# A change to a kernel

A Trainium2 kernel in raw Bass. Each change is traced through the code before it is run; then its result is given, and at the end why.

## The inputs

From the reference program:

~~~python
D_MODEL = 1024
BATCH = 1
SEQ = 1024
DEPTH = 2
N_POOL_LAYERS = DEPTH // 2
N_ATTN_LAYERS = DEPTH - N_POOL_LAYERS
POOL_WINDOWS = (2, 4, 8, 16)
N_POOL_GROUPS = len(POOL_WINDOWS)
POOL_GROUP_WIDTH = D_MODEL // N_POOL_GROUPS
HEAD_DIM = 64
N_HEADS = D_MODEL // HEAD_DIM
Q_BLOCK = 128
ATTN_SCALE = HEAD_DIM ** -0.5
NEG_BIG = -1e30
N_GROUPS = 4
EXPERTS_PER_GROUP = 4
N_EXPERTS = N_GROUPS * EXPERTS_PER_GROUP
TOP_K = 2
D_EXPERT = D_MODEL // 4
EPS = 1e-6
kernel_name = "yoco_pool_fox_hmoe_trunk"
_drawn_inputs = setup_inputs
def setup_inputs(seed: int = 0) -> dict:
    key = jax.random.key(seed)
    ks = jax.random.split(key, 21)
    f32 = jnp.float32
    D = D_MODEL
    HD_ALL = N_HEADS * HEAD_DIM
    GW = POOL_GROUP_WIDTH
    def nrm(k, shape, fan_in):
        return jax.random.normal(k, shape, f32) * fan_in ** -0.5
    def gain(k, shape):
        return 1.0 + 0.02 * jax.random.normal(k, shape, f32)
    return {
        "x": jax.random.normal(ks[0], (BATCH, SEQ, D), f32),
        "mix_norm": gain(ks[1], (DEPTH, D)),
        "ffn_norm": gain(ks[2], (DEPTH, D)),
        "pool_w": nrm(ks[3], (N_POOL_LAYERS, N_POOL_GROUPS, GW, GW), GW),
        "pool_scale": 0.5 + 0.05 * jax.random.normal(ks[4], (N_POOL_LAYERS, D), f32),
        "kv_norm": gain(ks[5], (D,)),
        "w_k": nrm(ks[6], (D, HD_ALL), D),
        "w_v": nrm(ks[7], (D, HD_ALL), D),
        "w_f": nrm(ks[8], (D, N_HEADS), D),
        "b_f": 2.0 + 0.5 * jax.random.normal(ks[9], (N_HEADS,), f32),
        "w_q": nrm(ks[10], (N_ATTN_LAYERS, D, HD_ALL), D),
        "w_o": nrm(ks[11], (N_ATTN_LAYERS, HD_ALL, D), HD_ALL),
        "router_g": nrm(ks[12], (DEPTH, D, N_GROUPS), D),
        "router_g_b": 0.01 * jax.random.normal(ks[13], (DEPTH, N_GROUPS), f32),
        "router_e": nrm(ks[14], (DEPTH, D, N_EXPERTS), D),
        "router_e_b": 0.01 * jax.random.normal(ks[15], (DEPTH, N_EXPERTS), f32),
        "w_gate": nrm(ks[16], (DEPTH, N_EXPERTS, D, D_EXPERT), D),
        "w_up": nrm(ks[17], (DEPTH, N_EXPERTS, D, D_EXPERT), D),
        "w_down": nrm(ks[18], (DEPTH, N_EXPERTS, D_EXPERT, D), D_EXPERT),
        "final_norm": gain(ks[19], (D,)),
    }
def setup_inputs(seed=0):
    import zlib
    import numpy as np
    out = dict(_drawn_inputs(seed))
    spreads = {}
    factors = {'kv_norm': 3.462, 'router_g_b': 4.47, 'router_e_b': 3.584, 'final_norm': 2.836}
    for name, (base, spread) in spreads.items():
        noise = np.random.default_rng([zlib.crc32(name.encode()), seed]).standard_normal(out[name].shape)
        drawn = base * np.exp(spread * noise) if base else spread * noise
        out[name] = __import__('jax').numpy.asarray(drawn.astype(out[name].dtype))
    for name, factor in factors.items():
        out[name] = (out[name] * factor).astype(out[name].dtype)
    return out
~~~

## The kernel

This version passes the check below. Parts that the changes do not touch are left out, as marked.

~~~python
import concourse.bass as bass
from concourse import mybir
F32 = mybir.dt.float32
F32R = mybir.dt.float32r
BF16 = mybir.dt.bfloat16
I32 = mybir.dt.int32
U32 = mybir.dt.uint32
ALU = mybir.AluOpType
ACT = mybir.ActivationFunctionType
AX = mybir.AxisListType
P = 128
S = 1024
D = 1024
T = S // P
K = D // P
HEADS, HD = 16, 64
# ... lines 17 to 19 left out
NE = G * E
FE = 256
KF = FE // P
TOPK = 2
BLOCKS = (TOPK * S + NE * (P - 1)) // P
# ... lines 25 to 28 left out
CH = 2048
# ... lines 30 to 32 left out
def trunk(nc, x, mix_norm, ffn_norm, pool_w, pool_scale, kv_norm, w_k, w_v, w_f, b_f, w_q, w_o,
          router_g, router_g_b, router_e, router_e_b, w_gate, w_up, w_down, final_norm, out):
    start = (nc.sbuf_base + 31) // 32 * 32
    REG = 32768
    R = [start, start + REG, start + 2 * REG]
    RAW0 = start + 3 * REG
    SPL0 = RAW0 + 6 * CH * 4
    SMALL0 = SPL0 + 6 * CH * 4
    small_at = [SMALL0]
    def at(name, shape, dtype, offset):
        return nc.alloc_sbuf_tensor_at(name, shape, dtype, offset=offset)
# ... lines 44 to 48 left out
    def small(name, shape, dtype=F32):
        t = at(name, shape, dtype, small_at[0])
        small_at[0] += size(shape, dtype)
        return t
# ... lines 53 to 60 left out
    w_hi = at("w_hi", [P, 3, CH], F32R, SPL0)
    w_lo = at("w_lo", [P, 3, CH], F32R, SPL0 + 3 * CH * 4)
    ident = small("ident", [P, P])
    ones = small("ones", [P, P])
    before = small("before", [P, P])
    upto = small("upto", [P, P])
# ... lines 67 to 69 left out
    stage = small("stage", [P, 4, 512], F32R)
    sumsq = small("sumsq", [P, T])
    inv = small("inv", [P, T])
    halfneg = small("halfneg", [P, T])
    gain_kv = small("gain_kv", [P, K])
    gain_q = small("gain_q", [P, K])
# ... lines 76 to 82 stand in the diff
    idx_now = small("idx_now", [P, 2], I32)
    idle = small("idle", [P, 1])
    limit = nc.sbuf_usable_end
    assert small_at[0] <= limit, small_at[0] - limit
    h0 = at("h0", [P, T, D], F32, R[0])
    h1 = at("h1", [P, T, D], F32, R[2])
    pool_x = at("pool_x", [P, T, D], F32, R[1])
    (band, band0, band_prev, dT_hi, dT_lo, gain_bc0, scale_bc, idx_row) = pack([
        ("band", [P, 4, P], F32), ("band0", [P, 4, P], F32), ("band_prev", [P, 4, P], F32),
# ... lines 92 to 97 stand in the diff
        m = {}
        def put(specs, offset, lim):
            for (name, shape, dtype), t in zip(specs, pack([(f"{n}_{L}", s, d) for n, s, d in specs], offset, lim)):
# ... lines 101 to 118 stand in the diff
    io4 = small("io4", [P, 4])
    thr = small("thr", [P, T])
    tokid = small("tokid", [P, T])
    assert small_at[0] <= limit, small_at[0] - limit
    hT_hi = at("hT_hi", [P, K, S], F32R, R[1])
    hT_lo = at("hT_lo", [P, K, S], F32R, R[2])
    (q1, q2, k1, k2) = pack([(n, [P, 2, S], F32R) for n in ("q1", "q2", "k1", "k2")], R[1], R[2])
    val = at("val", [P, T, D], F32, R[0])
    o_tok = at("o_tok", [P, T, D], F32, R[2])
    probs = at("probs", [P, 2, S], F32, RAW0 + 2 * CH * 4)
    probsT = at("probsT", [P, 2, S], F32, RAW0 + 3 * CH * 4)
# ... lines 130 to 136 stand in the diff
    ps = nc.alloc_psum_tensor("ps", [P, 8, 512], F32)
    def banks(a, n=1):
        return ps[:, a:a + n, :].rearrange("p b n -> p (b n)")
    xn_d = nc.dram_tensor("xn_d", [S, D], F32)
    y_d = nc.dram_tensor("y_d", [BLOCKS * P, D], F32)
    h_d = nc.dram_tensor("h_d", [S, D], F32)
# ... lines 143 to 146 left out
    def sem(name):
        return nc.alloc_semaphore(name=name)
    consts = sem("consts")
    x_in = [sem(f"x_in{t}") for t in range(T)]
    gains_in = sem("gains_in")
    loaded = [[sem(f"loaded{s}_{q}") for q in range(2)] for s in range(3)]
    hi_done = [sem(f"hi_done{s}") for s in range(3)]
    lo_done = [sem(f"lo_done{s}") for s in range(3)]
    used = [sem(f"used{s}") for s in range(3)]
# ... lines 156 to 158 left out
    sq_done = sem("sq_done")
    inv_done = sem("inv_done")
    dve_step = sem("dve_step")
    pool_step = sem("pool_step")
    act_step = sem("act_step")
    barrier = sem("barrier")
# ... lines 165 to 170 left out
    xn_done = sem("xn_done")
    xn_out = [sem("xn_out0"), sem("xn_out1")]
# ... lines 173 to 190 left out
    act_done = sem("act_done")
    aT_ps = sem("aT_ps")
    aT_hi_done = sem("aT_hi_done")
# ... lines 194 to 203 stand in the diff
    hT_lo_done = sem("hT_lo_done")
    wf_done = sem("wf_done")
# ... lines 206 to 212 stand in the diff
    ones_out = sem("ones_out")
    v_ps = sem("v_ps")
    v_done = sem("v_done")
# ... lines 216 to 237 left out
    PROJ = []
# ... lines 239 to 243 left out
    M_MOE1 = tuple(nxt)
# ... lines 245 to 249 left out
    def load(sp, s, m, par, parts, needed=None):
        sp_wait(sp, lo_done[s], m, -1)
        if needed is not None:
            sp.sem_inc(slot_free, 1)
# ... lines 254 to 266 left out
    def hi(act, s, m, par, gain=None):
        act.wait_ge(loaded[s][par], loaded_value(m, par))
        sp_wait(act, used[s], m, 0)
        src = raw[:, raw_slot(s, par), :]
        if gain is None:
            return act.activation(w_hi[:, s, :], src, ACT.Copy).then_inc(hi_done[s], 1)
        n = CH // K
        for k in range(K):
            ins = act.activation(w_hi[:, s, k * n:(k + 1) * n], src[:, k * n:(k + 1) * n], ACT.Copy,
                                 scale=gain[:, k:k + 1])
        ins.then_inc(hi_done[s], 1)
    def lo(dve, s, m, par, gain=None):
        dve.wait_ge(hi_done[s], m + 1)
        src = raw[:, raw_slot(s, par), :]
        if gain is None:
            return dve.tensor_tensor(w_lo[:, s, :], src, w_hi[:, s, :].bitcast(F32), ALU.subtract)\
                      .then_inc(lo_done[s], 1)
        n = CH // K
        for k in range(K):
            ins = dve.scalar_tensor_tensor(out=w_lo[:, s, k * n:(k + 1) * n], in0=src[:, k * n:(k + 1) * n],
                                           scalar=gain[:, k:k + 1],
                                           in1=w_hi[:, s, k * n:(k + 1) * n].bitcast(F32),
                                           op0=ALU.mult, op1=ALU.subtract)
        ins.then_inc(lo_done[s], 1)
    def three(pe, o, a_hi, a_lo, b_hi, b_lo, first, last):
        pe.matmul(o, a_hi, b_hi, start=first, stop=False)
        pe.matmul(o, a_hi, b_lo, start=False, stop=False)
        return pe.matmul(o, a_lo, b_hi, start=False, stop=last)
    n_barrier = {}
    def meet(eng, key):
        n_barrier[key] = n_barrier.get(key, 0) + 1
        eng.drain().then_inc(barrier, 1)
        eng.wait_ge(barrier, 4 * n_barrier[key])
# ... lines 300 to 322 left out
    def count(eng, *counts):
        eng.drain()
        for sems, n in counts:
            for sm in sems:
                eng.sem_inc(sm, n)
# ... lines 328 to 335 left out
    def bc(ap, shape):
        return ap.to_broadcast(shape)
    block = nc.Block()
    block.__enter__()
    def sp_moe(sp, L):
# ... lines 341 to 356 left out
        def store_y(b, par):
            sp.wait_ge(y_act, L * BLOCKS + b + 1)
            sp.dma_start(y_d[bass.ds(b * P, P), :], m["y"][:, par, :]).then_inc(y_out[par], 16)
# ... lines 360 to 364 left out
        def skip(b):
            for by_parity in loaded:
                for q in range(2):
                    sp.sem_inc(by_parity[q], 32)
            for q in range(2):
                sp.sem_inc(y_out[q], 16)
        def skip_last():
            sp.sem_inc(y_out[0], 32)
            sp.sem_inc(y_out[1], 16)
# ... lines 374 to 377 left out
    def proj_load(sp, i):
        w = (w_v, w_k, w_q[0], w_o[0])[i // 4]
        s, m = PROJ[i]
        c = i % 4
        src = w.rearrange("(p k) n -> p k n", k=K)[:, :, c * 256:(c + 1) * 256]
        load(sp, s, m, m % 2, [src[:, 0:4, :], src[:, 4:8, :]])
    @block.sync
    def _(sp):
        for t in range(T):
            sp.dma_start(h0[:, t, :], x[0, t * P:(t + 1) * P, :]).then_inc(x_in[t], 16)
            if t == 0:
                sp.dma_start(gain_bc0[:, :], mix_norm[0:1, :].partition_broadcast(P)).then_inc(gains_in, 16)
            if t == 2:
                pw = pool_w[0].rearrange("g (c p) d -> p g c d", p=P)
                for j in range(2):
                    dst = raw[:, 0, j * CH // 2:(j + 1) * CH // 2].rearrange("p (g c d) -> p g c d", g=2, c=2)
                    sp.dma_start(dst, pw[:, 2 * j:2 * j + 2, :, :]).then_inc(loaded[0][0], 16)
# ... lines 395 to 401 stand in the diff
        for L in range(2):
            m = moe_mem[L]
            sp.wait_ge(barrier, 4 * (1 if L == 0 else 4))
            for dst, src in ((m["gain"][:, :], ffn_norm[L:L + 1, :].partition_broadcast(P)),
                             (m["wr"][:, :, 0:G], router_g[L].rearrange("(p k) n -> p k n", k=K)),
                             (m["wr"][:, :, G:G + NE], router_e[L].rearrange("(p k) n -> p k n", k=K)),
                             (m["br"][:, 0:G], router_g_b[L:L + 1, :].partition_broadcast(P)),
                             (m["br"][:, G:G + NE], router_e_b[L:L + 1, :].partition_broadcast(P))):
                sp.dma_start(dst, src).then_inc(gains_in, 16)
# ... lines 411 to 422 stand in the diff
                  .then_inc(ones_out, 16)
            for half in range(2):
                cols = slice(512 * half, 512 * half + 512)
                sp.wait_ge(f_lo_done, half + 1)
                for row, j, d in ((66, 0, q2_d), (67, 1, q2_d), (64, 2, k2_d), (65, 3, k2_d)):
                    sp.dma_start(d[:, row, cols], stage[0:HEADS, j, :].bitcast(F32)).then_inc(f_out, 16)
            for i in range(4, 7):
                proj_load(sp, i)
            for c in range(8):
                proj_load(sp, 7 + c)
                for u in range(4):
                    n = 4 * c + u
                    i, par = n // 2 % 8, n % 2
                    half = n % 2
# ... lines 437 to 440 left out
                    sp.dma_start(full[2 * i:2 * i + 2, :, cols].rearrange("h d n -> (h d) n"),
                                 stage[:, 2 * par + jf, :].bitcast(F32)).then_inc(kq_out[par], 16)
                    for z in range(2):
                        sp.dma_start(aug[2 * i + z, 0:HD, cols],
                                     stage[HD * z:HD * z + HD, 2 * par + ja, :].bitcast(F32)).then_inc(kq_out[par], 16)
            proj_load(sp, 15)
            for q in range(2):
# ... lines 448 to 454 stand in the diff
                                 (q1[HD:P, par, :], ql_d[bass.ds(hd, 1), :, :]),
                                 (k1[0:HD, par, :], kh_d[bass.ds(hd, 1), :, :]),
                                 (k1[HD:P, par, :], kh_d[bass.ds(hd, 1), :, :]),
# ... lines 458 to 465 left out
                load_head(hd + 2, 0)
                sp.wait_ge(qk_ps, hd * T + 2 * T)
                load_head(hd + 3, 1)
# ... lines 469 to 475 stand in the diff
            sp.dma_start(out[0, t * P:(t + 1) * P, :], fin_out[:, t % 4, :]).then_inc(out_done[t % 4], 16)
        for q in range(4):
            sp.wait_ge(out_done[q], 16 * T // 4)
# ... lines 479 to 483 left out
    def rsqrt_tile(pool, t):
        n_inv[0] += 1
        pool.wait_ge(sq_done, n_inv[0])
        link(pool, "pool", pool.tensor_scalar(sumsq[:, t:t + 1], sumsq[:, t:t + 1], 1.0 / D, EPS, ALU.mult, ALU.add))
        pool.tensor_tensor(inv[:, t:t + 1], sumsq[:, t:t + 1], halfneg[:, t:t + 1], ALU.pow).then_inc(inv_done, 1)
    def pool_moe(pool, L):
# ... lines 490 to 495 left out
        def gather(b, par):
            if not isinstance(b, int) or b >= 2:
                pool.wait_ge(xT_ps, L * BLOCKS + b - 1)
            sp_wait(pool, idle_done, L * BLOCKS + b, 0)
            pool.tensor_copy(idx_now[:, par:par + 1], m["tok_i"][:, bass.ds(b, 1)]).then_inc(idx_done, 1)
            pool.wait_ge(idx_done, L * BLOCKS + b + 1)
            pool.tensor_tensor(idle[:, :], halfneg[:, 0:1], halfneg[:, 0:1], ALU.add).then_inc(idle_done, 1)
            pool.indirect_dma_start(
                out=m["xg"][:, par, :], out_offset=None, in_=xn_d[:, :],
                in_offset=bass.IndirectOffsetOnAxis(ap=idx_now[:, par:par + 1].bitcast(U32), axis=0),
# ... lines 506 to 508 left out
                gather(b + 1, 1 - par)
        gather(0, 0)
        blocks(pool, L, body, lambda b: count(pool, ((idx_done, idle_done), 2)), lambda: None,
# ... lines 512 to 525 stand in the diff
        pool.memset(ones[:, :], 1.0)
        pool.memset(ident[:, :], 0.0)
# ... lines 528 to 555 left out
        last.then_inc(consts, 1)
        for t in range(T):
# ... lines 558 to 572 stand in the diff
        N = L * BLOCKS
        h = (h0, h1)[L]
        for t in range(T):
            if t:
                act.wait_ge(sq_done, T * (1 + 2 * L) + t)
            act.activation(m["junk"][:, :], h[:, t, :], ACT.Square, accum_out=sumsq[:, t:t + 1]).then_inc(sq_done, 1)
# ... lines 579 to 581 left out
        for j in range(2):
            act.wait_ge(soft_in, 2 * L + j + 1)
            if j == 0:
                act.activation(m["t4"][:, :, :], m["t4"][:, :, :], ACT.Exp).then_inc(soft_out, 1)
            else:
                act.activation(m["e2"][:, :], m["e2"][:, :], ACT.Exp).then_inc(soft_out, 1)
        def xT_hi_(b, par):
            act.wait_ge(xT_ps, N + b + 1)
            if not isinstance(b, int) or b >= 2:
                act.wait_ge(used[1], base[1] + b - 1)
            act.activation(m["xT_hi"][:, par, :], banks(2, 2), ACT.Copy).then_inc(xT_hi_done, 1)
        def aT_hi_(b):
            act.wait_ge(aT_ps, N + b + 1)
            sp_wait(act, used[2], base[2] + b, 0)
            act.activation(m["aT_hi"][:, :], ps[:, 4, 0:FE], ACT.Copy).then_inc(aT_hi_done, 1)
        def y_copy(b, par):
            act.wait_ge(used[2], base[2] + b + 1)
            if not isinstance(b, int) or b >= 2:
                act.wait_ge(y_out[par], y_count(L, b, par))
            act.activation(m["y"][:, par, :], banks(5, 2), ACT.Copy).then_inc(y_act, 1)
        mask = fresh_mask(act, L)
        def body(b, par, first, last):
            def middle():
                act.wait_ge(used[1], base[1] + b + 1)
                if not first:
                    act.wait_ge(act_done, N + b)
                act.activation(m["silu"][:, :], ps[:, par, 0:FE], ACT.Silu).then_inc(silu_done, 1)
# ... lines 609 to 642 left out
    def router_T(act, m, L, t):
        act.wait_ge(rT_ps, T * L + t + 1)
        sp_wait(act, lg_ps, T * L + t, 0)
        act.activation(m["rT"][:, :], banks(2, 2) if t % 2 else banks(0, 2), ACT.Copy).then_inc(rT_done, 1)
    @block.scalar
    def _(act):
        act.dma_start(scale_bc[:, :], pool_scale[0:1, :].partition_broadcast(P)).then_inc(gains_in, 16)
        for t in range(T):
            act.wait_ge(x_in[t], 16)
            act.activation(pool_x[:, t, :], h0[:, t, :], ACT.Square, accum_out=sumsq[:, t:t + 1]).then_inc(sq_done, 1)
        act.wait_ge(pool_w_scaled, 1)
        act.activation(w_hi[:, 0, :], raw[:, 0, :], ACT.Copy).then_inc(hi_done[0], 1)
        for t in range(T):
            act.wait_ge(dT_ps, t + 1)
            if t >= 1:
                act.wait_ge(py_ps, t)
            act.activation(dT_hi[:, :, :].rearrange("p k n -> p (k n)"), banks(2 * (t % 2), 2), ACT.Copy)\
# ... lines 660 to 699 stand in the diff
            if n >= 2:
                act.wait_ge(kq_out[n % 2], 48 * (n // 2))
            elif n == 0:
                act.wait_ge(f_out, 128)
            scale = 1.0 if n < 16 else HD ** -0.5
            act.activation(stage[:, 2 * (n % 2), :], ps[:, n % 4, :], ACT.Copy, scale=scale).then_inc(kq_hi_done, 1)
# ... lines 706 to 710 left out
        def exp_(hd, i):
# ... lines 712 to 718 left out
            act.activation(probs[:, u, 0:n], banks(2 * u, 2)[:, 0:n], ACT.Exp, bias=neg_max[:, q:q + 1],
                           accum_out=row_sum[:, q:q + 1]).then_inc(exp_done, 1)
        def pT_late(hd, i):
            if ORDER[i] >= 4:
# ... lines 723 to 725 left out
                act.activation(probsT[:, i % 2, 512:512 + n], ps[:, 5, 0:n], ACT.Copy).then_inc(pT_act, 1)
# ... lines 727 to 734 left out
        act.wait_ge(lo_done[0], 36)
        act.wait_ge(lo_done[2], 35)
# ... lines 737 to 742 left out
        for t in range(T):
            act.wait_ge(oT_ps, t + 1)
            act.activation(oT_hi[:, :, t * P:(t + 1) * P], banks(2 * (t % 2), 2).rearrange("p (k n) -> p k n", k=K),
                           ACT.Copy).then_inc(oT_hi_done, 1)
# ... lines 747 to 758 stand in the diff
        h = (h0, h1)[L]
        dve.wait_ge(gains_in, 16 * (11 if L == 0 else 16))
        for t in range(T):
            dve.wait_ge(inv_done, T * (1 + 2 * L) + t + 1)
# ... lines 763 to 765 left out
            dve.scalar_tensor_tensor(out=m["xn"][:, t % 2, :], in0=h[:, t, :], scalar=inv[:, t:t + 1],
                                     in1=m["gain"][:, :], op0=ALU.mult, op1=ALU.mult).then_inc(xn_done, 1)
        def do(ins):
            link(dve, "dve", ins)
# ... lines 770 to 788 left out
        dve.sem_inc(soft_in, 1)
# ... lines 790 to 793 left out
        do(dve.scalar_tensor_tensor(out=m["es"][:, :, :], in0=m["o1"][:, :, :], scalar=3 * NEG, in1=m["es"][:, :, :],
                                    op0=ALU.mult, op1=ALU.add))
        first_max(m["es"][:, :, :], m["m2"], m["gi"], m["o2"][:, :, :])
        do(dve.tensor_tensor(m["e2"][:, :], m["m2"][:, :], m["m1"][:, :], ALU.subtract))
        dve.sem_inc(soft_in, 1)
# ... lines 799 to 805 left out
        dve.sem_inc(sel_done, 1)
# ... lines 807 to 824 left out
        do(dve.scalar_tensor_tensor(out=m["pf"][:, :, :], in0=bc(m["base"][:, :].unsqueeze(1), [P, T, NE]),
                                    scalar=float(P), in1=ps[:, 6, 0:P].rearrange("p (t e) -> p t e", t=T),
                                    op0=ALU.mult, op1=ALU.add))
# ... lines 828 to 835 stand in the diff
        do(dve.tensor_tensor(m["slot_of"][:, :, :], bc(iota_p[:, :].unsqueeze(1), [P, 2 * T, P]),
                             bc(m["part"][:, 0, :].unsqueeze(2), [P, 2 * T, P]), ALU.is_equal))
# ... lines 838 to 844 left out
        dve.tensor_copy(m["tok_i"][:, :], ps[:, 6, 256:256 + NB]).then_inc(tok_done, 1)
        def combine_weights():
            dve.wait_ge(soft_out, 2 * L + 1)
            do(dve.tensor_reduce(m["gw"][:, :], m["t4"][:, :, :], AX.X, ALU.add))
            do(dve.reciprocal(m["gw"][:, :], m["gw"][:, :]))
# ... lines 850 to 857 stand in the diff
               .then_inc(xT_lo_done, 1)
        def aT_lo_(b):
# ... lines 860 to 863 left out
        def body(b, par, first, last):
# ... lines 865 to 886 left out
            with dve.Else():
                count(dve, (lo_done[2:3], 1))
        def skip(b):
# ... lines 890 to 909 stand in the diff
            link(dve, "dve", ins)
        dve.wait_ge(consts, 1)
# ... lines 912 to 920 left out
        dve.wait_ge(gains_in, 16 * 6)
# ... lines 922 to 926 left out
        for t in range(T):
            dve.wait_ge(inv_done, t + 1)
            dve.scalar_tensor_tensor(out=pool_x[:, t, :], in0=h0[:, t, :], scalar=inv[:, t:t + 1],
                                     in1=gain_bc0[:, :], op0=ALU.mult, op1=ALU.mult).then_inc(poolx_done, 1)
        dve.wait_ge(hi_done[0], 1)
        dve.tensor_tensor(w_lo[:, 0, :], raw[:, 0, :], w_hi[:, 0, :].bitcast(F32), ALU.subtract).then_inc(lo_done[0], 1)
        for t in range(T):
            dve.wait_ge(dT_hi_done, t + 1)
            dve.tensor_tensor(dT_lo[:, :, :].rearrange("p k n -> p (k n)"), banks(2 * (t % 2), 2),
                              dT_hi[:, :, :].rearrange("p k n -> p (k n)").bitcast(F32), ALU.subtract)\
               .then_inc(dT_lo_done, 1)
# ... lines 938 to 973 stand in the diff
            dve.wait_ge(kq_hi_done, n + 1)
            scale = 1.0 if n < 16 else HD ** -0.5
# ... lines 976 to 990 left out
        def pT_early(hd, i):
            dve.wait_ge(pT_ps, hd * T + i + 1)
            n = min(ORDER[i] + 1, 4) * P
            dve.tensor_copy(probsT[:, i % 2, 0:n], ps[:, 4, 0:n]).then_inc(pT_dve, 1)
        def o_(hd, i):
# ... lines 996 to 999 left out
            dve.tensor_scalar(o_tok[:, ORDER[i], bass.ds(hd * HD, HD)], ps[:, 6 + u, 0:HD], row_inv[:, u:u + 1], None,
                              ALU.mult).then_inc(o_done, 1)
# ... lines 1002 to 1020 left out
        for t in range(T):
            dve.wait_ge(oT_hi_done, t + 1)
            dve.tensor_tensor(oT_lo[:, :, t * P:(t + 1) * P], banks(2 * (t % 2), 2).rearrange("p (k n) -> p k n", k=K),
                              oT_hi[:, :, t * P:(t + 1) * P].bitcast(F32), ALU.subtract).then_inc(oT_lo_done, 1)
        for c in range(4):
            if c == 1:
                lo(dve, *PROJ[15], PROJ[15][1] % 2)
            for t in range(T):
                n = T * c + t
                if c == 0:
                    dve.wait_ge(h_back[t], 16)
                dve.wait_ge(op_ps, n + 1)
# ... lines 1033 to 1047 stand in the diff
            ins = pe.transpose(dst[:, k * P:(k + 1) * P], src[:, k:n * P:n], ident[:, :])
        return ins
    def pe_moe(pe, L):
# ... lines 1051 to 1053 left out
        pe.wait_ge(gains_in, 16 * (11 if L == 0 else 16))
# ... lines 1055 to 1073 left out
        pe.matmul(ps[:, 6, P:P + NE], ones[:, :], m["cum"][:, T, :], start=True, stop=True).then_inc(rank_ps, 1)
# ... lines 1075 to 1083 left out
        def gate_up(b, par, s):
            pe.wait_ge(lo_done[s], base[s] + b + 1)
# ... lines 1086 to 1096 left out
            ins.then_inc(used[s], 1)
# ... lines 1098 to 1101 left out
        def down(b):
            pe.wait_ge(lo_done[2], base[2] + b + 1)
# ... lines 1104 to 1111 left out
            ins.then_inc(used[2], 1)
# ... lines 1113 to 1131 left out
    def _(pe):
# ... lines 1133 to 1147 left out
        for t in range(T):
# ... lines 1149 to 1151 left out
            if t == 0:
                pe.wait_ge(lo_done[0], 1)
# ... lines 1154 to 1160 left out
                                c == 0, c == 1)
            ins.then_inc(py_ps, 1)
            if t == T - 1:
# ... lines 1164 to 1214 stand in the diff
            for r in range(2):
                for half in range(2):
                    n = 4 * c + 2 * r + half
# ... lines 1218 to 1224 stand in the diff
                        ins = three(pe, ps[:, n % 4, :], w_hi[:, s, w], w_lo[:, s, w], hT_hi[:, k, tok],
                                    hT_lo[:, k, tok], k == 0, k == K - 1)
                    ins.then_inc(kq_ps, 1)
            pe.drain().then_inc(used[s], 1)
# ... lines 1229 to 1287 left out
        for c in range(4):
            s, mm = PROJ[12 + c]
            pe.wait_ge(lo_done[s], mm + 1)
            for t in range(T):
# ... lines 1292 to 1296 left out
                for k in range(K):
                    w = slice(k * 256, (k + 1) * 256)
                    ins = three(pe, ps[:, 4 + n % 4, 0:256], oT_hi[:, k, t * P:(t + 1) * P],
                                oT_lo[:, k, t * P:(t + 1) * P], w_hi[:, s, w], w_lo[:, s, w], k == 0, k == K - 1)
                ins.then_inc(op_ps, 1)
# ... lines 1302 to 1308 stand in the diff
def kernel(**inputs):
    import numpy as np
    import concourse.bacc as bacc
# ... lines 1312 to 1322 left out
~~~

## The check

Each version is built for the chip and then run in the instruction-level simulator with its race detector on. The run must end, and the outputs must be finite and agree with the reference within bounds. A version can fail by a data race, a semaphore race, a deadlock, NaN or inf, wrong values, a read of memory that it has not written, or a refusal by the build. The simulator fills memory that was never written with NaN and refuses most reads of bytes that still belong to an earlier tile. The race detector takes semaphore waits and drains, with what follows from them, as order. Queue order serves between TensorE's matmuls and transposes, except in the row-tile case below; on another engine it does not order a compute instruction's write after an earlier compute instruction's read, whatever the distance. It also counts as data races, when nothing orders them, two engines on one PSUM bank and 32-partition quadrant, reads included; two matmuls from different row tiles of one tiling mode into one bank and quadrant; and two Pool instructions in which different Q7 cores both read or both write the same 16 partitions, the cores being counted from each operand's start partition. A wait on an engine's compute instruction covers its earlier compute instructions. Most reads of SBUF or PSUM bytes last written under another tensor's name are refused, padding included.

## Change 1, to the kernel above

~~~diff
--- before.py
+++ after.py
@@ -76,7 +76,7 @@
     wf_raw = small("wf_raw", [P, K, HEADS])
     wf_hi = small("wf_hi", [P, K, HEADS], F32R)
     wf_lo = small("wf_lo", [P, K, HEADS], F32R)
-    bf_bc = small("bf_bc", [P, HEADS])
+    bf_col = small("bf_col", [P, 1])
     neg_max = small("neg_max", [P, 4])
     row_sum = small("row_sum", [P, 4])
     row_inv = small("row_inv", [P, 2])
@@ -92,6 +92,9 @@
         ("dT_hi", [P, K, P], F32R), ("dT_lo", [P, K, P], F32R),
         ("gain_bc0", [P, D], F32), ("scale_bc", [P, D], F32), ("idx_row", [P, P], F32)],
         R[2], R[2] + REG)
+    wt = small("wt", [P, 2, T])
+    pos_i = small("pos_i", [P, 2, T], I32)
+    yg = [at(f"yg{n}", [P, 2, D], F32, SPL0 + slot * CH * 4) for n, slot in enumerate((0, 2, 3, 5))]
     moe_mem = []
     for L in range(2):
         A, B = (R[1], R[2]) if L == 0 else (R[1], R[0])
@@ -101,18 +104,18 @@
                 m[name] = t
         put([("xn", [P, 2, D], F32), ("xg", [P, 2, D], F32), ("xT_hi", [P, 2, D], F32R),
              ("xT_lo", [P, 2, D], F32R)], A, A + REG)
-        put([("yg", [P, 4, D], F32), ("slot_of", [P, 2 * T, P], F32), ("junk", [P, D], F32)], A, A + REG)
+        put([("slot_of", [P, 2 * T, P], F32), ("junk", [P, D], F32)], A, A + REG)
         put([("y", [P, 2, D], F32), ("gain", [P, D], F32), ("rT", [P, D], F32), ("act", [P, FE], F32),
              ("silu", [P, FE], F32), ("aT_hi", [P, FE], F32R), ("aT_lo", [P, FE], F32R),
              ("wr", [P, K, G + NE], F32), ("br", [P, G + NE], F32), ("lg", [P, T, G + NE], F32),
              ("gm", [P, T], F32), ("t4", [P, T, G], F32), ("gi", [P, T], F32), ("og", [P, T, G], F32),
              ("gw", [P, T], F32), ("t16", [P, T, NE], F32), ("es", [P, T, E], F32),
              ("m1", [P, T], F32), ("m2", [P, T], F32), ("o1", [P, T, E], F32), ("o2", [P, T, E], F32),
-             ("e2", [P, T], F32), ("wt", [P, 2, T], F32),
+             ("e2", [P, T], F32),
              ("s1", [P, T, NE], F32), ("s2", [P, T, NE], F32), ("sel", [P, T, NE], F32),
              ("cum", [P, T + 1, NE], F32), ("cmp", [P, NB * NE], F32), ("nb", [P, NE], F32),
              ("end", [P, NE], F32), ("base", [P, NE], F32), ("zero", [P, NE], F32), ("pf", [P, T, NE], F32),
-             ("pos", [P, 2, T], F32), ("pos_i", [P, 2, T], I32), ("part_i", [P, 2, 2 * T], I32),
+             ("pos", [P, 2, T], F32), ("part_i", [P, 2, 2 * T], I32),
              ("part", [P, 2, 2 * T], F32), ("blk_of", [P, 2 * T, NB], F32),
              ("tok_i", [P, NB], I32), ("tab", [P, 3, NB], F32), ("tab_i", [P, 3, NB], I32), ("bit", [P, NB], F32)], B, B + REG)
         moe_mem.append(m)
@@ -130,7 +133,8 @@
     oT_hi = at("oT_hi", [P, K, S], F32R, R[1])
     oT_lo = at("oT_lo", [P, K, S], F32R, R[0])
     xhat = at("xhat", [P, 2, D], F32, RAW0 + 2 * CH * 4)
-    zf = at("zf", [P, 3, T * HEADS], F32, RAW0 + 3 * CH * 4)
+    square = at("square", [P, D], F32, RAW0 + 3 * CH * 4)
+    zf = at("zf", [P, 2, S], F32, RAW0 + 3 * CH * 4)
     fin_gain = at("fin_gain", [P, D], F32, R[1])
     fin_out = at("fin_out", [P, 4, D], F32, R[1] + 4096)
     fin_junk = at("fin_junk", [P, D], F32, R[1] + 5 * 4096)
@@ -194,10 +198,10 @@
     aT_lo_done = sem("aT_lo_done")
     y_act = sem("y_act")
     y_out = [sem("y_out0"), sem("y_out1")]
-    y_back = [sem("y_back0"), sem("y_back1")]
+    y_back = [sem(f"y_back{q}") for q in range(4)]
     y_added = sem("y_added")
     xhat_done = sem("xhat_done")
-    h_spilled = sem("h_spilled")
+    h_spilled = [sem(f"h_spilled{t}") for t in range(T)]
     h_back = [sem(f"h_back{t}") for t in range(T)]
     hT_ps = sem("hT_ps")
     hT_hi_done = sem("hT_hi_done")
@@ -206,7 +210,6 @@
     z_ps = sem("z_ps")
     zf_dve = sem("zf_dve")
     zf_act = sem("zf_act")
-    f_ps = sem("f_ps")
     f_hi_done = sem("f_hi_done")
     f_lo_done = sem("f_lo_done")
     f_out = sem("f_out")
@@ -395,7 +398,7 @@
         sp.dma_start(gain_kv[:, :], kv_norm.rearrange("(p k) -> p k", k=K)).then_inc(gains_in, 16)
         sp.dma_start(gain_q[:, :], mix_norm[1].rearrange("(p k) -> p k", k=K)).then_inc(gains_in, 16)
         sp.dma_start(wf_raw[:, :, :], w_f.rearrange("(p k) n -> p k n", k=K)).then_inc(gains_in, 16)
-        sp.dma_start(bf_bc[:, :], b_f.unsqueeze(0).partition_broadcast(P)).then_inc(gains_in, 16)
+        sp.dma_start(bf_col[0:HEADS, :], b_f.unsqueeze(1)).then_inc(gains_in, 16)
         sp.wait_ge(consts, 1)
         sp.dma_start(y_d[LEAST * P:, :].rearrange("(p b) (c n) -> p (b c) n", p=P, n=P),
                      bc(ones[:, :].unsqueeze(1), [P, (BLOCKS - LEAST) * D // P, P])).then_inc(y_cleared, 16)
@@ -411,12 +414,12 @@
             sp_moe(sp, L)
             if L == 1:
                 break
-            for i in range(3):
-                proj_load(sp, i)
-            sp.wait_ge(y_added, T)
+            proj_load(sp, 0)
             for t in range(T):
-                sp.dma_start(h_d[t * P:(t + 1) * P, :], h0[:, t, :]).then_inc(h_spilled, 16)
-            proj_load(sp, 3)
+                sp.wait_ge(y_added, t + 1)
+                sp.dma_start(h_d[t * P:(t + 1) * P, :], h0[:, t, :]).then_inc(h_spilled[t], 16)
+                if t in (3, 5, 7):
+                    proj_load(sp, (t - 1) // 2)
             for d, row in ((q2_d, HD), (q2_d, HD + 1), (k2_d, HD + 2), (k2_d, HD + 3)):
                 sp.dma_start(d[:, row, :].rearrange("h (c n) -> h c n", n=P),
                              ones[0:HEADS, :].unsqueeze(1).to_broadcast([HEADS, S // P, P]))\
@@ -448,7 +451,6 @@
                 sp.wait_ge(kq_out[q], 48 * 16)
             sp.wait_ge(f_out, 128)
             sp.wait_ge(ones_out, 64)
-            sp.wait_ge(h_spilled, 16 * T)
             sp.wait_ge(barrier, 4 * 2)
             def load_head(hd, par):
                 for dst, src in ((q1[0:HD, par, :], q2_d[bass.ds(hd, 1), 0:HD, :]),
@@ -469,7 +471,7 @@
             for t in range(T):
                 sp.wait_ge(oT_ps, t + 1)
                 sp.dma_start(h1[:, t, :], h_d[t * P:(t + 1) * P, :]).then_inc(h_back[t], 16)
-        sp.wait_ge(barrier, 4 * 5)
+        sp.wait_ge(used[1], M_MOE1[1] + BLOCKS)
         sp.dma_start(fin_gain[:, :], final_norm.unsqueeze(0).partition_broadcast(P)).then_inc(gains_in, 16)
         for t in range(T):
             sp.wait_ge(fin_done, t + 1)
@@ -512,14 +514,20 @@
                lambda: count(pool, ((idx_done, idle_done), 1)))
         pool.wait_ge(y_out[0], 16 * 16 * (L + 1))
         pool.wait_ge(y_out[1], 16 * 15 * (L + 1))
-        for t in range(T):
-            if t >= 2:
-                pool.wait_ge(y_added, T * L + t - 1)
+        def gather_y(t):
+            if t >= 4:
+                pool.wait_ge(y_added, T * L + t - 3)
             for j in range(2):
                 pool.indirect_dma_start(
-                    out=m["yg"][:, 2 * (t % 2) + j, :], out_offset=None, in_=y_d[:, :],
-                    in_offset=bass.IndirectOffsetOnAxis(ap=m["pos_i"][:, j, t:t + 1].bitcast(U32), axis=0),
-                ).then_inc(y_back[t % 2], 16)
+                    out=yg[t % 4][:, j, :], out_offset=None, in_=y_d[:, :],
+                    in_offset=bass.IndirectOffsetOnAxis(ap=pos_i[:, j, t:t + 1].bitcast(U32), axis=0),
+                ).then_inc(y_back[t % 4], 16)
+        for t in range(4):
+            gather_y(t)
+        for t in range(T):
+            if t + 4 < T:
+                gather_y(t + 4)
+            rsqrt_tile(pool, t)
     @block.gpsimd
     def _(pool):
         pool.memset(halfneg[:, :], -0.5)
@@ -558,15 +566,10 @@
             rsqrt_tile(pool, t)
         meet(pool, "pool")
         pool_moe(pool, 0)
-        for t in range(T):
-            rsqrt_tile(pool, t)
         meet(pool, "pool")
         meet(pool, "pool")
         meet(pool, "pool")
         pool_moe(pool, 1)
-        meet(pool, "pool")
-        for t in range(T):
-            rsqrt_tile(pool, t)
     def act_moe(act, L):
         m = moe_mem[L]
         base = M_MOE[L]
@@ -660,40 +663,61 @@
                .then_inc(dT_hi_done, 1)
         meet(act, "act")
         act_moe(act, 0)
-        for t in range(T):
-            act.wait_ge(y_added, t + 1)
+        hi(act, *PROJ[0], PROJ[0][1] % 2, gain_kv)
+        for t in range(T + 2):
+            if t < T:
+                act.wait_ge(y_added, t + 1)
+                if t:
+                    act.wait_ge(sq_done, 2 * T + t)
+                act.activation(square[:, :], h0[:, t, :], ACT.Square, accum_out=sumsq[:, t:t + 1])\
+                   .then_inc(sq_done, 1)
+            if 1 <= t <= T:
+                if t >= 3:
+                    act.wait_ge(hT_ps, t - 2)
+                act.wait_ge(inv_done, 2 * T + t)
+                act.activation(xhat[:, (t - 1) % 2, :], h0[:, t - 1, :], ACT.Copy, scale=inv[:, t - 1:t])\
+                   .then_inc(xhat_done, 1)
             if t >= 2:
                 act.wait_ge(hT_ps, t - 1)
-            act.activation(xhat[:, t % 2, :], h0[:, t, :], ACT.Square, accum_out=sumsq[:, t:t + 1]).then_inc(sq_done, 1)
-            act.wait_ge(inv_done, 2 * T + t + 1)
-            act.wait_ge(sq_done, 2 * T + t + 1)
-            act.activation(xhat[:, t % 2, :], h0[:, t, :], ACT.Copy, scale=inv[:, t:t + 1]).then_inc(xhat_done, 1)
-            act.wait_ge(hT_ps, t + 1)
-            act.wait_ge(y_added, T)
-            act.activation(hT_hi[:, :, t * P:(t + 1) * P], banks(2 * (t % 2), 2).rearrange("p (k n) -> p k n", k=K),
-                           ACT.Copy).then_inc(hT_hi_done, 1)
+                act.activation(hT_hi[:, :, (t - 2) * P:(t - 1) * P],
+                               banks(2 * (t % 2), 2).rearrange("p (k n) -> p k n", k=K), ACT.Copy)\
+                   .then_inc(hT_hi_done, 1)
+        def v_copy(c, t):
+            n = T * c + t
+            act.wait_ge(v_ps, n + 1)
+            if c == 0:
+                act.wait_ge(h_spilled[t], 16)
+                act.wait_ge(xhat_done, t + 1)
+            act.activation(val[:, t, c * 256:(c + 1) * 256], ps[:, 4 + n % 4, 0:256], ACT.Copy).then_inc(v_done, 1)
+        for t in range(4):
+            v_copy(0, t)
+        act.wait_ge(y_added, T)
+        hi(act, *PROJ[1], PROJ[1][1] % 2, gain_kv)
+        for t in range(4, T):
+            v_copy(0, t)
         act.wait_ge(gains_in, 16 * 11)
         for k in range(K):
             act.activation(wf_hi[:, k, :], wf_raw[:, k, :], ACT.Copy, scale=gain_kv[:, k:k + 1]).then_inc(wf_done, 1)
-        for i in range(3):
-            hi(act, *PROJ[i], PROJ[i][1] % 2, gain_kv)
+        hi(act, *PROJ[2], PROJ[2][1] % 2, gain_kv)
+        hi(act, *PROJ[3], PROJ[3][1] % 2, gain_kv)
         act.wait_ge(zf_dve, 1)
-        act.activation(zf[:, 1, :], zf[:, 1, :], ACT.Exp, scale=-1.0).then_inc(zf_act, 1)
+        act.activation(zf[0:HEADS, 1, :], zf[0:HEADS, 1, :], ACT.Exp, scale=-1.0).then_inc(zf_act, 1)
         act.wait_ge(zf_act, 1)
-        act.activation(zf[:, 1, :], zf[:, 1, :], ACT.Ln, bias=1.0).then_inc(zf_act, 1)
-        act.wait_ge(h_spilled, 16 * T)
-        for c in range(4):
+        act.activation(zf[0:HEADS, 1, :], zf[0:HEADS, 1, :], ACT.Ln, bias=1.0).then_inc(zf_act, 1)
+        for t in range(T):
+            v_copy(1, t)
+        hi(act, *PROJ[4], PROJ[4][1] % 2, gain_kv)
+        for half in range(2):
+            act.wait_ge(zf_dve, 2)
+            if half:
+                act.wait_ge(f_out, 64)
+                act.wait_ge(f_lo_done, 1)
+            act.activation(stage[0:HEADS, 0, :], zf[0:HEADS, 0, 512 * half:512 * half + 512], ACT.Copy)\
+               .then_inc(f_hi_done, 1)
+        for c in range(2, 4):
             for t in range(T):
-                n = T * c + t
-                act.wait_ge(v_ps, n + 1)
-                act.activation(val[:, t, c * 256:(c + 1) * 256], ps[:, n % 4, 0:256], ACT.Copy).then_inc(v_done, 1)
+                v_copy(c, t)
             hi(act, *PROJ[c + 3], PROJ[c + 3][1] % 2, gain_kv)
-            if c == 0:
-                for half in range(2):
-                    act.wait_ge(f_ps, 1)
-                    if half:
-                        act.wait_ge(f_out, 64)
-                    act.activation(stage[0:HEADS, 0, :], ps[0:HEADS, 6 + half, :], ACT.Copy).then_inc(f_hi_done, 1)
         hi_next = 7
         for n in range(32):
             act.wait_ge(kq_ps, n + 1)
@@ -747,12 +771,12 @@
         hi(act, *PROJ[15], PROJ[15][1] % 2)
         meet(act, "act")
         act_moe(act, 1)
-        meet(act, "act")
-        for t in range(T):
+        for t in range(T):
+            act.wait_ge(y_added, T + t + 1)
             if t:
                 act.wait_ge(sq_done, 4 * T + t)
             act.activation(fin_junk[:, :], h1[:, t, :], ACT.Square, accum_out=sumsq[:, t:t + 1]).then_inc(sq_done, 1)
-    def dve_moe(dve, L):
+    def dve_moe(dve, L, follow):
         m = moe_mem[L]
         base = M_MOE[L]
         N = L * BLOCKS
@@ -828,8 +852,8 @@
         for j, s_ in enumerate(("s1", "s2")):
             do(dve.tensor_tensor(m["t16"][:, :, :], m["pf"][:, :, :], m[s_][:, :, :], ALU.mult))
             do(dve.tensor_reduce(m["pos"][:, j, :], m["t16"][:, :, :], AX.X, ALU.add))
-        do(dve.tensor_copy(m["pos_i"][:, :, :], m["pos"][:, :, :]))
-        flat_i = m["pos_i"][:, :, :].rearrange("p j t -> p (j t)")
+        do(dve.tensor_copy(pos_i[:, :, :], m["pos"][:, :, :]))
+        flat_i = pos_i[:, :, :].rearrange("p j t -> p (j t)")
         do(dve.tensor_scalar(m["part_i"][:, 0, :], flat_i, P - 1, None, ALU.bitwise_and))
         do(dve.tensor_scalar(m["part_i"][:, 1, :], flat_i, 7, None, ALU.arith_shift_right))
         do(dve.tensor_copy(m["part"][:, :, :], m["part_i"][:, :, :]))
@@ -850,8 +874,8 @@
             dve.wait_ge(soft_out, 2 * L + 2)
             do(dve.tensor_scalar(m["m1"][:, :], m["e2"][:, :], 1.0, None, ALU.add))
             do(dve.reciprocal(m["m1"][:, :], m["m1"][:, :]))
-            do(dve.tensor_tensor(m["wt"][:, 0, :], m["m1"][:, :], m["gw"][:, :], ALU.mult))
-            do(dve.tensor_tensor(m["wt"][:, 1, :], m["wt"][:, 0, :], m["e2"][:, :], ALU.mult))
+            do(dve.tensor_tensor(wt[:, 0, :], m["m1"][:, :], m["gw"][:, :], ALU.mult))
+            do(dve.tensor_tensor(wt[:, 1, :], wt[:, 0, :], m["e2"][:, :], ALU.mult))
         def xT_lo_(b, par):
             dve.wait_ge(xT_hi_done, N + b + 1)
             dve.tensor_tensor(m["xT_lo"][:, par, :], banks(2, 2), m["xT_hi"][:, par, :].bitcast(F32), ALU.subtract)\
@@ -890,20 +914,23 @@
             count(dve, ((aT_lo_done, xT_lo_done, *lo_done, act_done), 2))
         def skip_last():
             count(dve, ((xT_lo_done, *lo_done[0:2]), 1), ((lo_done[2], act_done), 2), ((aT_lo_done,), 3))
+        combine_weights()
         lo(dve, 0, base[0], base[0] % 2)
         lo(dve, 1, base[1], base[1] % 2)
         xT_lo_(0, 0)
         blocks(dve, L, body, skip, lambda: aT_lo_(BLOCKS - 1), skip_last)
-        combine_weights()
-        for t in range(T):
-            dve.wait_ge(y_back[t % 2], 128 * L + 32 * (t // 2 + 1))
+        if L == 0:
+            lo(dve, *PROJ[0], PROJ[0][1] % 2, gain_kv)
+        for t in range(T):
+            dve.wait_ge(y_back[t % 4], 64 * L + 32 * (t // 4 + 1))
             for j in range(2):
-                ins = dve.scalar_tensor_tensor(out=h[:, t, :], in0=m["yg"][:, 2 * (t % 2) + j, :],
-                                               scalar=m["wt"][:, j, t:t + 1], in1=h[:, t, :],
+                ins = dve.scalar_tensor_tensor(out=h[:, t, :], in0=yg[t % 4][:, j, :],
+                                               scalar=wt[:, j, t:t + 1], in1=h[:, t, :],
                                                op0=ALU.mult, op1=ALU.add)
                 if j == 0:
                     do(ins)
             ins.then_inc(y_added, 1)
+            follow(t)
     @block.vector
     def _(dve):
         def do(ins):
@@ -938,36 +965,40 @@
             dve.wait_ge(py_ps, t + 1)
             dve.tensor_tensor(h0[:, t, :], h0[:, t, :], banks(4 + 2 * (t % 2), 2), ALU.add).then_inc(h_done, 1)
         meet(dve, "dve")
-        dve_moe(dve, 0)
-        for t in range(T):
+        def hT_lo_(t):
             dve.wait_ge(hT_hi_done, t + 1)
             dve.tensor_tensor(hT_lo[:, :, t * P:(t + 1) * P], banks(2 * (t % 2), 2).rearrange("p (k n) -> p k n", k=K),
                               hT_hi[:, :, t * P:(t + 1) * P].bitcast(F32), ALU.subtract).then_inc(hT_lo_done, 1)
+        dve_moe(dve, 0, lambda t: hT_lo_(t - 3) if t >= 3 else None)
+        for t in range(T - 3, T):
+            hT_lo_(t)
+        lo(dve, *PROJ[1], PROJ[1][1] % 2, gain_kv)
         for k in range(K):
             dve.wait_ge(wf_done, K)
             dve.scalar_tensor_tensor(out=wf_lo[:, k, :], in0=wf_raw[:, k, :], scalar=gain_kv[:, k:k + 1],
                                      in1=wf_hi[:, k, :].bitcast(F32), op0=ALU.mult, op1=ALU.subtract)\
                .then_inc(wf_done, 1)
-        for i in range(3):
-            lo(dve, *PROJ[i], PROJ[i][1] % 2, gain_kv)
+        lo(dve, *PROJ[2], PROJ[2][1] % 2, gain_kv)
+        lo(dve, *PROJ[3], PROJ[3][1] % 2, gain_kv)
         dve.wait_ge(z_ps, 1)
-        zt = "p (t n) -> p t n"
-        do(dve.tensor_tensor(zf[:, 0, :].rearrange(zt, t=T), ps[:, 4, 0:P].rearrange(zt, t=T),
-                             bc(bf_bc[:, :].unsqueeze(1), [P, T, HEADS]), ALU.add))
-        do(dve.tensor_scalar(zf[:, 2, :], zf[:, 0, :], 0.0, None, ALU.min))
-        dve.scalar_tensor_tensor(out=zf[:, 1, :], in0=zf[:, 0, :], scalar=-1.0, in1=zf[:, 0, :],
-                                 op0=ALU.mult, op1=ALU.max).then_inc(zf_dve, 1)
+        z, lf, ln_ = banks(0, 2)[0:HEADS, :], zf[0:HEADS, 0, :], zf[0:HEADS, 1, :]
+        do(dve.tensor_scalar(lf, z, bf_col[0:HEADS, :], None, ALU.add))
+        do(dve.scalar_tensor_tensor(out=ln_, in0=lf, scalar=-1.0, in1=lf, op0=ALU.mult, op1=ALU.max))
+        dve.sem_inc(zf_dve, 1)
+        do(dve.tensor_scalar(lf, lf, 0.0, None, ALU.min))
         dve.wait_ge(zf_act, 2)
-        dve.tensor_tensor(zf[:, 0, :], zf[:, 2, :], zf[:, 1, :], ALU.subtract).then_inc(zf_dve, 1)
-        lo(dve, *PROJ[3], PROJ[3][1] % 2, gain_kv)
+        dve.tensor_tensor_scan(lf, lf, ln_, 0.0, ALU.add, ALU.subtract).then_inc(zf_dve, 1)
+        lo(dve, *PROJ[4], PROJ[4][1] % 2, gain_kv)
         for half in range(2):
             dve.wait_ge(f_hi_done, half + 1)
-            do(dve.tensor_tensor(stage[0:HEADS, 1, :], ps[0:HEADS, 6 + half, :],
+            if half:
+                dve.wait_ge(f_out, 64)
+            do(dve.tensor_tensor(stage[0:HEADS, 1, :], lf[:, 512 * half:512 * half + 512],
                                  stage[0:HEADS, 0, :].bitcast(F32), ALU.subtract))
             do(dve.tensor_scalar(stage[0:HEADS, 2, :], stage[0:HEADS, 0, :].bitcast(F32), -1.0, None, ALU.mult))
             dve.tensor_scalar(stage[0:HEADS, 3, :], stage[0:HEADS, 1, :].bitcast(F32), -1.0, None, ALU.mult)\
                .then_inc(f_lo_done, 1)
-        for i in range(4, 7):
+        for i in range(5, 7):
             lo(dve, *PROJ[i], PROJ[i][1] % 2, gain_kv)
         lo_next = 7
         for n in range(32):
@@ -1033,15 +1064,16 @@
                 hv = h1[:, t, c * 256:(c + 1) * 256]
                 dve.tensor_tensor(hv, hv, ps[:, 4 + n % 4, 0:256], ALU.add).then_inc(op_done, 1)
         meet(dve, "dve")
-        dve_moe(dve, 1)
-        meet(dve, "dve")
-        dve.wait_ge(gains_in, 16 * 17)
-        for t in range(T):
+        def final(t):
             dve.wait_ge(inv_done, 4 * T + t + 1)
+            if t == 0:
+                dve.wait_ge(gains_in, 16 * 17)
             if t >= 4:
                 dve.wait_ge(out_done[t % 4], 16)
             dve.scalar_tensor_tensor(out=fin_out[:, t % 4, :], in0=h1[:, t, :], scalar=inv[:, t:t + 1],
                                      in1=fin_gain[:, :], op0=ALU.mult, op1=ALU.mult).then_inc(fin_done, 1)
+        dve_moe(dve, 1, lambda t: final(t - 1) if t else None)
+        final(T - 1)
     def transposes(pe, src, bank, n):
         dst = banks(bank, 2) if n * P > 512 else ps[:, bank, :]
         for k in range(n):
@@ -1164,51 +1196,41 @@
                 pe.drain().then_inc(used[0], 1)
         meet(pe, "pe")
         pe_moe(pe, 0)
-        for t in range(T):
-            pe.wait_ge(xhat_done, t + 1)
-            if t >= 2:
-                pe.wait_ge(hT_lo_done, t - 1)
-            transposes(pe, xhat[:, t % 2, :], 2 * (t % 2), K).then_inc(hT_ps, 1)
-        pe.wait_ge(hT_lo_done, T)
+        def v_tile(c, t):
+            s, mm = PROJ[c]
+            n = T * c + t
+            if n >= 4:
+                pe.wait_ge(v_done, n - 3)
+            for k in range(K):
+                w = slice(k * 256, (k + 1) * 256)
+                ins = three(pe, ps[:, 4 + n % 4, 0:256], hT_hi[:, k, t * P:(t + 1) * P],
+                            hT_lo[:, k, t * P:(t + 1) * P], w_hi[:, s, w], w_lo[:, s, w], k == 0, k == K - 1)
+            ins.then_inc(v_ps, 1)
+        for t in range(T + 3):
+            if t < T:
+                pe.wait_ge(xhat_done, t + 1)
+                if t >= 2:
+                    pe.wait_ge(hT_lo_done, t - 1)
+                transposes(pe, xhat[:, t % 2, :], 2 * (t % 2), K).then_inc(hT_ps, 1)
+            if t == 3:
+                pe.wait_ge(lo_done[PROJ[0][0]], PROJ[0][1] + 1)
+            if t >= 3:
+                pe.wait_ge(hT_lo_done, t - 2)
+                v_tile(0, t - 3)
+        pe.drain().then_inc(used[PROJ[0][0]], 1)
         pe.wait_ge(wf_done, 2 * K)
-        for t in range(T):
+        for half in range(2):
+            tok = slice(512 * half, 512 * half + 512)
             for k in range(K):
-                ins = three(pe, ps[:, 4, t * HEADS:(t + 1) * HEADS], hT_hi[:, k, t * P:(t + 1) * P],
-                            hT_lo[:, k, t * P:(t + 1) * P], wf_hi[:, k, :], wf_lo[:, k, :], k == 0, k == K - 1)
+                ins = three(pe, ps[0:HEADS, half, :], wf_hi[:, k, :], wf_lo[:, k, :], hT_hi[:, k, tok],
+                            hT_lo[:, k, tok], k == 0, k == K - 1)
         ins.then_inc(z_ps, 1)
-        def v_tiles(c):
+        for c in range(1, 4):
             s, mm = PROJ[c]
             pe.wait_ge(lo_done[s], mm + 1)
             for t in range(T):
-                n = T * c + t
-                if n >= 4:
-                    pe.wait_ge(v_done, n - 3)
-                for k in range(K):
-                    w = slice(k * 256, (k + 1) * 256)
-                    ins = three(pe, ps[:, n % 4, 0:256], hT_hi[:, k, t * P:(t + 1) * P], hT_lo[:, k, t * P:(t + 1) * P],
-                                w_hi[:, s, w], w_lo[:, s, w], k == 0, k == K - 1)
-                ins.then_inc(v_ps, 1)
+                v_tile(c, t)
             pe.drain().then_inc(used[s], 1)
-        v_tiles(0)
-        pe.wait_ge(zf_dve, 2)
-        for half in range(2):
-            o = ps[0:HEADS, 6 + half, :]
-            for j in range(4 * half + 4):
-                lf = zf[:, 0, j * HEADS:(j + 1) * HEADS]
-                first = max(0, j - 4 * half)
-                if j >= 4 * half:
-                    pe.matmul(o[:, first * P:(first + 1) * P], lf, upto[:, :], start=(j == 0), stop=False,
-                              skip_group_check=True)
-                    for c in range(first + 1, 4):
-                        pe.matmul(o[:, c * P:(c + 1) * P], lf, ones[:, :], start=False, stop=False,
-                                  skip_group_check=True)
-                else:
-                    for c in range(4):
-                        pe.matmul(o[:, c * P:(c + 1) * P], lf, ones[:, :], start=(j == 0 and c == 0), stop=False,
-                                  skip_group_check=True)
-        pe.drain().then_inc(f_ps, 1)
-        for c in range(1, 4):
-            v_tiles(c)
         for c in range(8):
             s, mm = PROJ[4 + c]
             pe.wait_ge(lo_done[s], mm + 1)
@@ -1218,7 +1240,7 @@
                     if n >= 4:
                         pe.wait_ge(kq_lo_done, n - 3)
                     elif n == 0:
-                        pe.wait_ge(v_done, 4 * T)
+                        pe.wait_ge(zf_dve, 1)
                     for k in range(K):
                         w = slice(k * 256 + r * P, k * 256 + (r + 1) * P)
                         tok = slice(512 * half, 512 * half + 512)
@@ -1302,7 +1324,6 @@
             pe.drain().then_inc(used[s], 1)
         meet(pe, "pe")
         pe_moe(pe, 1)
-        meet(pe, "pe")
     block.__exit__(None, None, None)
 _INS = ['x', 'mix_norm', 'ffn_norm', 'pool_w', 'pool_scale', 'kv_norm', 'w_k', 'w_v', 'w_f', 'b_f', 'w_q', 'w_o',
         'router_g', 'router_g_b', 'router_e', 'router_e_b', 'w_gate', 'w_up', 'w_down', 'final_norm']
~~~

### Trace

1. Hunks in order.
   - `bf_bc` becomes `bf_col` [P,1]. `wt` and `pos_i` leave the MoE region for `small`. `yg` leaves region A for four 8192-byte tensors at split slots 0, 2, 3, 5.
   - `square` and `zf` [P,2,S] sit in the raw area. `y_back` becomes four semaphores and `h_spilled` eight. `f_ps` goes.
   - SP: loads `b_f` as a column, loads PROJ[0] early, spills per tile with PROJ[1..3] loaded at t = 3, 5, 7, drops the bulk `h_spilled` wait, and waits on `used[1]` before `fin_gain`.
   - Pool: gathers four deep, with `rsqrt_tile` moved inside. One final `meet` is removed.
   - ACT: software-pipelines the square/xhat/hT loop, interleaves `v_copy` with `hi`, and writes `stage` from `zf`.
   - DVE: early `combine_weights`, `lo` of PROJ[0], `follow`, and a scan in place of matmuls.
   - PE: `v_tile` in banks 4-7, z in banks 0-1 with heads on partitions, cumulative matmuls removed.

2. Space. `yg[n]` is 2·1024·4 = 8192 bytes, exactly CH·4. `small` grows by about 64+64 bytes less the shrink of `bf_bc`. The value of `nc.sbuf_base` is not shown and several small tensors are left out, so the total cannot be formed; region B shrinks by 128 bytes.

3. Does a `yg` gather overwrite weights in use? The slots are `w_hi[0]`, `w_hi[2]`, `w_lo[0]`, `w_lo[2]`. Pool first waits on `y_out[0]` for 16·16 and `y_out[1]` for 16·15, i.e. 31 blocks. Each store follows `y_act`, which follows `used[2]`, so PE has finished with the weights. PROJ[0] is split while the gathers run, so it must use slot 1; the PROJ table is left out. The late `hi` of PROJ[1] follows `act.wait_ge(y_added, T)`.

4. Do the gather counts fit? Tiles t and t+4 share `y_back[t % 4]`, each adding 2·16 = 32. DVE waits for 64L + 32(t//4+1): 32 for t=0, 64 for t=7, 96 for t=0 at L=1. Reuse at t=4 waits for `y_added` ≥ 8L+1. The counts agree.

5. Can the ACT/PE pipeline stop in the first phase?
   - ACT t=0: waits `y_added` 1, squares. Pool's `rsqrt_tile(0)` comes after gathers 0..4; gather 4 needs `y_added` 1, which DVE gives after gather 0, already issued.
   - ACT t=1: xhat(0). PE t=0 transposes. ACT t=2 copies hT(0).
   - DVE `follow(3)` runs `hT_lo_(0)`, needing `hT_hi_done` 1, which needs ACT t=2 and hence `y_added` 3, already given.
   - PE t=3 waits for `lo_done` of PROJ[0]. SP loaded it first, ACT's `hi` precedes its loop, and DVE's `lo` precedes the tile loop.
   - PE t=7: transposes first (`hT_ps` 8), then `v_tile(0,4)` waits for `v_done` 1. ACT's t=9 needs only `hT_ps` 8, so ACT leaves the loop and does `v_copy(0,0)`. No stop here.

6. Is `val` written over `h0` too soon? Both are in R[0]. `v_copy(0,t)` waits `h_spilled[t]` ≥ 16 and `xhat_done` t+1, covering the DMA read and ACT's own read. DVE's last access is covered through `y_added`, which the spill awaited.

7. Does `hT_lo` in R[2] meet live MoE data? `wt` and `pos_i` were moved to `small`; `combine_weights` now runs before the blocks. The y stores are complete before any gather, hence before `y_back`. DVE's write also waits `hT_hi_done`, which covers its older reads through `y_added`. That line closes it.

8. ACT continues.
   - `hi` of PROJ[1] is loaded at SP t=3.
   - `v_copy(0,4..7)`, `wf_hi`, then `hi` of PROJ[2] and PROJ[3] (loaded at t=5 and t=7) follow. SP reaches those because `y_added` reaches 8.
   - PE gives z after `wf_done` 16, and DVE reaches `zf_dve` 1 after `lo` of PROJ[3].
   - ACT does Exp and Ln. DVE's scan brings `zf_dve` to 2. `tensor_tensor_scan` with `initial=0`, add then subtract, gives the running sum of min(z,0) − log1p(exp(−|z|)), which is the intended value.
   - ACT then runs `v_copy(1,0..7)`, served by PROJ[1].

9. Next on ACT is `hi(act, *PROJ[4], PROJ[4][1] % 2, gain_kv)`, placed before `for half in range(2)` with its `.then_inc(f_hi_done, 1)`. `hi` starts with `act.wait_ge(loaded[s][par], loaded_value(m, par))`. Who loads PROJ[4]?
   - SP's new sequence is PROJ[0], then (t−1)//2 = 1, 2, 3. PROJ[4] is not among them.
   - The unchanged SP lines follow: `for half in range(2):` `sp.wait_ge(f_lo_done, half + 1)`, then `for i in range(4, 7): proj_load(sp, i)`. So the load of PROJ[4] is issued only after `f_lo_done` reaches 2.

10. What raises `f_lo_done`? Only DVE's half loop, which waits `f_hi_done` ≥ half+1 and itself now stands after `lo(dve, *PROJ[4], ...)`, which waits `hi_done` of that same load. `f_hi_done` is raised only by ACT's half loop, after its `hi` of PROJ[4]. The circle is: ACT waits for the load, SP waits for `f_lo_done`, DVE waits for `hi_done`. All three stand at first pass. In the earlier order ACT did `hi(PROJ[3])`, then the f copies, then `hi(PROJ[4])` after c=1, so the circle did not exist.

11. Could the wait be met by other increments? The `skip` routine adds 32 per skipped load, standing in for loads that did not occur. `loaded_value` itself is left out, but the wait would have to pass without its DMA, which would break the scheme for every load.

12. Remaining places. The removed last `meet` is gone from all four engines, so barrier counts stay consistent. The `fin_gain` load waits for PE's last gate/up on `used[1]`, after which region A's `xn` is idle. `z` in banks 0-1 is read by DVE, and PE's later kq matmuls wait `zf_dve` 1, raised after the read. The raw mapping for `square` and `xhat` is left out.

13. Weighing: the printed lines before the stop show ordered accesses, though the raw slot mapping is unseen. The wait circle of steps 9-10 is independent of data and timing. The forecast is that ACT, SP and DVE block for ever in the projection phase of the attention layer, with PE stalling behind them.

Verdict before the run: it deadlocks (chance of passing: 3 in 100).

### Result

The version failed with a data race.

~~~text
RaceCondition: Single-core race (core 0)
WRITE(slot_of_0_95) without proper synchronization with prior op READ(xn_0_91) that updates xn_out0 to 64, but this WRITE only waited on xn_out0 >= 48. The prior op is SDMA packets on HWDGE queue of SP (qSPDynamicHW) engines 0,1,2,3,4,5,6,7,8,9,10,11,12,13,14,15 (#27 on engine 0).
Prior Instruction I-243 :  SP DMACopy wait:S[xn_done]>=7 out=[dt.float32@xn_d_set+786432:[[1024, 128], [1, 1024]]] in=[dt.float32@xn_0_91_set:[[2048, 128], [1, 1024]]] queue=qSPDynamicHW mode=Copy oob_is_err=True cce_op=AluOpType.bypass single_packet=False ant_dge_precooked=True  update:S[xn_out0]+=16
Current Instruction I-4077 : DVE TensorTensor wait:S[dve_step]>=74 out=[dt.float32@slot_of_0_95_set:[[2048, 128], [1, 2048]]] in=[dt.float32@iota_p_56_set:[[128, 128], [0, 16], [1, 128]], dt.float32@part_0_131_set:[[32, 128], [1, 16], [0, 128]]] op=AluOpType.is_equal  update:S[dve_step]++1
~~~

## Trying a fix

DVE's write of `slot_of` (I-4077) has waited only for `xn_out0` >= 48, while SP's store of `xn` (I-243) raises it to 64. Removing `yg` (4·1024·4 = 16384 bytes) from the second `put` slid `slot_of` from A+16384, over `xT_hi`, to A, exactly `xn`'s 8192 bytes; `junk` slid onto `xg`. Offsets can supply the old separation from the stores. Starting that `put` at `A + REG // 2` restores both offsets without an extra wait and keeps `yg` outside. Behind it stands the circle of trace steps 9 and 10: PROJ[4]'s load follows `f_lo_done` 2, its split precedes the f copies. Splitting after them, on ACT and DVE, needs no earlier load into the raw area, where `xhat` and `zf` live.

~~~diff
--- before.py
+++ after.py
@@ -105,5 +105,5 @@
         put([("xn", [P, 2, D], F32), ("xg", [P, 2, D], F32), ("xT_hi", [P, 2, D], F32R),
              ("xT_lo", [P, 2, D], F32R)], A, A + REG)
-        put([("slot_of", [P, 2 * T, P], F32), ("junk", [P, D], F32)], A, A + REG)
+        put([("slot_of", [P, 2 * T, P], F32), ("junk", [P, D], F32)], A + REG // 2, A + REG)
         put([("y", [P, 2, D], F32), ("gain", [P, D], F32), ("rT", [P, D], F32), ("act", [P, FE], F32),
              ("silu", [P, FE], F32), ("aT_hi", [P, FE], F32R), ("aT_lo", [P, FE], F32R),
@@ -707,5 +707,4 @@
         for t in range(T):
             v_copy(1, t)
-        hi(act, *PROJ[4], PROJ[4][1] % 2, gain_kv)
         for half in range(2):
             act.wait_ge(zf_dve, 2)
@@ -715,4 +714,5 @@
             act.activation(stage[0:HEADS, 0, :], zf[0:HEADS, 0, 512 * half:512 * half + 512], ACT.Copy)\
                .then_inc(f_hi_done, 1)
+        hi(act, *PROJ[4], PROJ[4][1] % 2, gain_kv)
         for c in range(2, 4):
             for t in range(T):
@@ -989,5 +989,4 @@
         dve.wait_ge(zf_act, 2)
         dve.tensor_tensor_scan(lf, lf, ln_, 0.0, ALU.add, ALU.subtract).then_inc(zf_dve, 1)
-        lo(dve, *PROJ[4], PROJ[4][1] % 2, gain_kv)
         for half in range(2):
             dve.wait_ge(f_hi_done, half + 1)
@@ -999,5 +998,5 @@
             dve.tensor_scalar(stage[0:HEADS, 3, :], stage[0:HEADS, 1, :].bitcast(F32), -1.0, None, ALU.mult)\
                .then_inc(f_lo_done, 1)
-        for i in range(5, 7):
+        for i in range(4, 7):
             lo(dve, *PROJ[i], PROJ[i][1] % 2, gain_kv)
         lo_next = 7
~~~

`slot_of` and `junk` take 12288 bytes from A+16384, inside the region and clear of `xn`, at the offsets of the passing version. The f copies no longer need PROJ[4], so `f_lo_done` reaches 2, SP loads it and both splits follow in the same order. No count changes. The remaining risk is a third fault in the pipelined projection or final phase, where the raw slot mapping and PROJ table are left out; the printed waits look complete. Chance of passing: 77 in 100.

The patched version passed the check.

The run confirms that the patched version ends without a race or a stop; it was not run on a chip, and neither cure was run alone. Both faults are cured with no wait added. What is given up is a part of the change: PROJ[4] is again split after the f copies. The offsets in the cause rest on the left-out body of `pack`, which the message and the pass fit.

## Why change 1 failed

One rule of order decides the race. By the Trainium skill's page on DMA, only the full completion increment means that all of a DMA's data has landed; a wait for it shows that the reading has finished too. Before the change no such wait was needed here, because `slot_of` and `junk` lay clear of both `xn` and `xg`.

The second fault's rule is that a wait can end only if its increment does not itself depend on what stands behind that wait.

On a chip a late store could send `slot_of` bytes into `xn_d`, which the gathers read. Many DVE instructions lie between, so harm is possible rather than certain; not run.

The trace in hindsight. Step 2 formed size totals and never placed the remaining tensors. It should have quoted `put([("slot_of", [P, 2 * T, P], F32), ("junk", [P, D], F32)], A, A + REG)` and summed offsets beside the `xn` line above it. Step 1 recorded that `yg` leaves region A, yet no step asked what moved down. Step 13's claim of ordered accesses before the stop was therefore false. Both `put` lines, the shapes, `xn_d` and the `xn_out` semaphores were printed. SP's store of `xn` and the exact wait of 48 were not, but no printed `slot_of` line waits for `xn_out`.

Steps 9 and 10 hold: the circle follows from the code, but it lies later than the race, so the failing run did not reach it. The patched version, which splits PROJ[4] after the f copies on ACT and DVE, does not have it.

To carry over. When a tensor is removed from, added to or resized in a sequentially packed, overlaid region, recompute the byte offset of every tensor after it. For each new overlap, find what orders the new access after the earlier reads and writes of those bytes; for a DMA, a wait for its full completion increment does.
